# A change to a kernel

A Trainium2 kernel in raw Bass. Each change is traced through the code before it is run; then its result is given, and at the end why.

## The inputs

From the reference program:

~~~python
D_MODEL = 1024
BATCH = 1
SEQ = 128
DEPTH = 2
DEC_BATCH = 1
DEC_SEQ = 256
PAST_LEN = 128
GRID_W = 64
A_HEADS = 4
A_DH = 64
A_DV = 128
B_HEADS = 8
B_DH = 64
NA_ROWS = 8
NA_COLS = 16
C_HEADS = 4
C_DK = 64
C_DV = 128
RET_CHUNK = 128
N_BRANCH = 3
N_EXPERTS = 16
EXPERT_FF = 1024
EC_FACTOR = 2
ROPE_BASE = 10000.0
EPS = 1e-6
Q_BLOCK = 128
NEG_INF = -1e30
A_QK = A_HEADS * 2 * A_DH
A_V = A_HEADS * A_DV
B_W = B_HEADS * B_DH
C_QK = C_HEADS * C_DK
C_V = C_HEADS * C_DV
D_IN = 2 * A_QK + A_V + 3 * B_W + 2 * C_QK + 2 * C_V + N_BRANCH * D_MODEL
kernel_name = 'hybrid_diffusion_trunk_step'
~~~

The reference program's inputs, by name, type and shape:

~~~text
x_prompt: float32 [1, 128, 1024]
x_sample: float32 [1, 256, 1024]
cache_a_k: float32 [1, 2, 128, 4, 2, 64]
cache_a_v: float32 [1, 2, 128, 4, 128]
cache_b_k: float32 [1, 2, 128, 8, 64]
cache_b_v: float32 [1, 2, 128, 8, 64]
state_c_fwd: float32 [1, 2, 4, 64, 128]
state_c_bwd: float32 [1, 2, 4, 64, 128]
c: float32 [1, 1024]
c_ctx: float32 [1024]
w_mod: float32 [2, 1024, 6144]
b_mod: float32 [2, 6144]
norm_mix: float32 [2, 1024]
norm_ffn: float32 [2, 1024]
w_in: float32 [2, 1024, 7680]
diff_lambda: float32 [2, 4, 64]
diff_norm: float32 [2, 512]
na_rpb: float32 [2, 8, 15, 31]
ret_decay: float32 [2, 2, 4]
ret_norm: float32 [2, 512]
w_proj_a: float32 [2, 512, 1024]
w_proj_b: float32 [2, 512, 1024]
w_proj_c: float32 [2, 512, 1024]
w_out: float32 [2, 1024, 1024]
w_router: float32 [2, 1024, 16]
w_exp_gate: float32 [2, 16, 1024, 1024]
w_exp_up: float32 [2, 16, 1024, 1024]
w_exp_down: float32 [2, 16, 1024, 1024]
norm_final: float32 [1024]
~~~

## The kernel

This version passes the check below. Parts that the changes do not touch are left out, as marked.

~~~python
import math
from contextlib import ExitStack
import numpy as np
import concourse.bass as bass
from concourse import mybir
F32 = mybir.dt.float32
ALU = mybir.AluOpType
ACT = mybir.ActivationFunctionType
AX_X = mybir.AxisListType.X
P = 128
D = 1024
KD = D // P
NBLK = 3
T = NBLK * P
CTX = slice(0, P)
LAT = slice(P, T)
DEPTH = 2
GRID_W = 64
HEADS_A = 4
HEADS_B = 8
HEADS_C = 4
RPB_ROWS, RPB_COLS = 15, 31
NE = 16
CAP_CTX = 2 * P // NE
CAP_LAT = 2 * (T - P) // NE
HALF = P // 2
QUAD = 4
QUADS = NE // QUAD
SLOTS = 32
ROWS = CAP_LAT + CAP_CTX
EPS = 1e-6
SCALE = 64 ** -0.5
NEG = -1e30
SLAB = 512
# ... lines 35 to 42 stand in the diff
for _name, _width in (("ident", P), ("ones", P), ("eps", 1), ("one", 1), ("rot", P), ("cos", 2 * P), ("sin", 2 * P),
                      ("below", P), ("above", P), ("is_below", P), ("is_above", P),
                      ("since", P), ("until", P), ("k_until", 1), ("k_since", 1),
                      ("slot", SLOTS), ("window", GRID_W), ("gather_experts", NE)):
# ... lines 47 to 91 left out
    layer = np.zeros((DEPTH, 2), np.float32)
    for l in range(DEPTH):
        lam_init = 0.8 - 0.6 * math.exp(-0.3 * l)
        layer[l] = lam_init, 1.0 - lam_init
    return t, layer
def build(nc, x_in, cvec, cache_kT, cache_v, state_in_dram, w_mod, layer_vectors, layer_scalars,
# ... lines 98 to 102 left out
    with ctx:
# ... lines 104 to 109 left out
        modT_all = sb("modT", [P, DEPTH, 48, 2])
        mod_columns = sb("mod_columns", [P, 12 * 32])
        scale_mix_all = sb("scale_mix", [P, DEPTH, KD, 2])
# ... lines 113 to 115 left out
        square_mem = sb("square", [P, T + SLAB])
        square = square_mem[:, 0:2 * T].rearrange("p (u t) -> p u t", u=2)
        rs = sb("rs", [P, T])
        tmp = sb("tmp", [P, 2, T])
# ... lines 120 to 124 left out
        probsT = wide_cols[:, KD * T + 2048 + 4 * T:KD * T + 2048 + 8 * T].rearrange("p (a b t) -> p a b t", a=2, b=2)
# ... lines 126 to 147 left out
        def c_(name):
            a, b = CONST_AT[name]
            return const[:, a:b]
        ident = c_("ident")
        ones = c_("ones")
# ... lines 153 to 155 left out
        v_rows = dense[:, 24 * T:24 * T + 9 * SLAB].rearrange("p (m b e) -> p m b e", m=3, b=NBLK)
# ... lines 157 to 161 left out
        bias = [bias0, bias1]
# ... lines 163 to 166 left out
        kc_cols = kcT[:].rearrange("p c t -> p (c t)")
# ... lines 168 to 172 left out
        sum_sq = tmp[:, 0, :]
        h_rows = hT[:].rearrange("p k t -> p (k t)").rearrange("p (b d) -> p b d", b=NBLK)
# ... lines 175 to 187 left out
        xgT_by_slot = xgT[:, 0:KD * QUAD * ROWS].rearrange("p (k s) -> p k s", s=ROWS)
        assert 4096 + KD * QUAD * ROWS + 16 == DENSE - 8192
        pick = tmp[:, 0, :].rearrange("p (b e s) -> p b e s", b=NBLK, e=QUAD)
# ... lines 191 to 200 left out
        left = square[:, 0, :]
        chosen = square[:, 1, :]
        place = tmp[:, 0, :]
        psum = ctx.enter_context(nc.psum_tensor("psum", [P, 8, SLAB], F32))
        Z = [0, 1]
        S = [2, 3]
        TR = [4, 7]
        O = [5, 6]
        H_BANKS = Z + S + O
        XG = [Z[0], Z[1], O[0]]
        SC = [Z[0], Z[1], O[0], O[1]]
        def sem(name, per_layer=0):
            s = ctx.enter_context(nc.semaphore(name))
            counts.append((s, per_layer))
            return s
        counts = []
        def from_layer(layer):
            def at(s, n):
                return layer * [k for other, k in counts if other is s][0] + n
            return at
        slab_in = [sem(f"slab_in{i}") for i in range(RING)]
        slab_rest = [sem(f"slab_rest{i}") for i in range(RING)]
        expert_in = [sem(f"expert_in{i}") for i in range(EXPERT_BUFFERS)]
        chain_in = [sem(f"chain_in{i}") for i in range(CHAIN_MODS)]
# ... lines 225 to 227 left out
        const_in_sb = sem("const_in_sb")
# ... lines 229 to 235 left out
        z_read = sem("z_read")
# ... lines 237 to 255 left out
        nsum = sem("nsum", 2)
        rs_ready = sem("rs_ready", 2)
        mod1_ready = sem("mod1_ready", 1)
        mod2_ready = sem("mod2_ready", 1)
        mod3_ready = sem("mod3_ready", 1)
        norm_mul = sem("norm_mul", 2 * KD)
        h_act = sem("h_act", KD)
        h_dve = sem("h_dve", KD)
        rot_full = sem("rot_full", 8)
        rope_done = sem("rope_done", 8)
        ko_st = sem("ko_st", 32)
        v_stored = sem("v_stored", 32)
        bias_ready = sem("bias_ready", 2)
        s_full = sem("s_full", 24)
# ... lines 270 to 313 left out
        hr_tr = sem("hr_tr", 2 * NBLK)
        hr_ev = sem("hr_ev", 2 * NBLK)
        rows_zero = sem("rows_zero", 3)
# ... lines 317 to 325 stand in the diff
        pgT_read = sem("pgT_read", QUADS)
        gate_h = sem("gate_h", 2 * NE)
        up_h = sem("up_h", 2 * NE)
        silu_ready = sem("silu_ready", NE)
        hid_ready = sem("hid_ready", NE)
        down_full = sem("down_full", 2 * NE)
        down_act = sem("down_act", NE)
        down_dve = sem("down_dve", NE)
        sc_full = sem("sc_full", KD * QUADS)
        sc_read = sem("sc_read", KD * QUADS)
        V, A_, G, M = nc.vector, nc.scalar, nc.gpsimd, nc.tensor
        def chain(eng, s):
# ... lines 338 to 344 left out
        def transpose(out, in_):
            n = in_.shape[0]
            return M.matmul(out, in_, ident[0:n, 0:n], start=True, stop=True, is_transpose=True)
        UNITS = 12
        A_STEPS = UNITS + 2
        Z_FIRST = 11
# ... lines 351 to 353 left out
                    + [(5, j, "rows") for j in range(NBLK)]
                    + [(6, j, "T") for j in range(4)] + [(7, j, "rows") for j in range(NBLK)]
                    + [(8, j, "T") for j in range(4)])
# ... lines 357 to 376 stand in the diff
            for n in range(1, len(m)):
                steps += [("modT",) + m[n - 1], ("mod",) + m[n]]
            return steps + [("modT",) + m[-1]]
        CHAIN_FILL = [chain_fill(l) for l in range(DEPTH)]
        FILL = [x for l in range(DEPTH) for x in START_FILL[l] + [("z", l, g) for g in range(Z_FIRST)]
                + [y for step in A_FILL[l] + B_FILL[l] for y in step] + CHAIN_FILL[l]]
# ... lines 383 to 395 stand in the diff
                 + [x for b in range(3) for x in (("w_in", 9 + 2 * b), ("branch", b), ("w_in", 10 + 2 * b))] + [("w_out", 0), ("w_out", 1)]
                 for l in range(DEPTH)]
        def landed(l, n):
            before = sum(len([m for m in range(len(SLABS[k])) if m % RING == n % RING]) for k in range(l))
            return 16 * (before + n // RING + 1)
# ... lines 401 to 451 left out
        with nc.Block() as block:
            @block.sync
            def _(sp):
                def load_slab(layer, n):
                    to, of = slab_into(layer, n), slab_source(layer, n)
                    half = to.shape[1] // 2
# ... lines 458 to 466 left out
                for layer in range(DEPTH):
# ... lines 468 to 472 left out
                    EARLY = 3
                    def buffer_free(i):
# ... lines 475 to 483 left out
                        else:
                            wait_slab_free(sp, layer, SLABS[layer].index(FREED_LAST[(3, 5, 6, 7).index(i)]))
                    first_w_in = len(START_MODS[layer])
                    early_at = [SLABS[layer].index(x) for x in (("w_in", 13), ("branch", 2), ("w_in", 14))]
                    for n in range(first_w_in if layer == 0 else 0, len(SLABS[layer])):
                        if n == (first_w_in + 1 if layer == 0 else RING):
                            if layer == 0:
                                sp.dma_start(const[:, CONST_HEAD:], const_in[:, CONST_HEAD:]).then_inc(const_in_sb, 16)
                                sp.dma_start(final_gain[:], norm_final).then_inc(const_in_sb, 16)
                            else:
                                sp.wait_ge(chunk_ready, layer)
                                sp.wait_ge(sc_full, layer * KD * QUADS)
                            sp.dma_start(layer_rows[:], bass.AP(layer_scalars.tensor, layer_scalars.offset + layer * 266, [[0, P], [1, 266]])).then_inc(small_in, 16)
                            sp.dma_start(kcT[:], cache_kT[layer]).then_inc(keys_in, 16)
                        if n == first_w_in + 3:
# ... lines 499 to 501 left out
                            for b in range(2):
                                sp.dma_start(bias[b], rpb_bias[layer, b]).then_inc(bias_in, 16)
                        if n in early_at:
                            buffer_free(early_at.index(n))
                            load_expert(early_at.index(n))
                        if n >= RING:
                            wait_slab_free(sp, layer, n - RING)
                        else:
                            signal, count = expert_used(layer - 1, last_in_buffer(ring_position(layer - 1, n % RING)))
                            sp.wait_ge(signal, count)
                        load_slab(layer, n)
# ... lines 513 to 519 stand in the diff
                        elif i < EXPERT_BUFFERS:
                            buffer_free(i)
                        else:
                            signal, count = expert_used(layer, i - EXPERT_BUFFERS)
# ... lines 524 to 532 left out
            def _(pool):
                link = chain(pool, pool_link)
                pool.wait_ge(const_in_sb, 32)
                for layer in range(DEPTH):
# ... lines 537 to 543 left out
                    for b in bias:
                        rows = b.rearrange("p h (r c) -> p (h r) c", c=GRID_W)
                        G.tensor_tensor(rows, rows, c_("window").unsqueeze(1).to_broadcast([P, 32, GRID_W]), ALU.add).then_inc(bias_ready, 1)
# ... lines 547 to 552 left out
                    G.memset(xgT[:, KD * QUAD * ROWS:KD * QUAD * ROWS + 16], 0.0).then_inc(rows_zero, 1)
            @block.tensor
            def _(pe):
                pe.wait_ge(c_ready, 1)
# ... lines 557 to 573 stand in the diff
                    def mod_slab(l, j):
                        f = f_of("mod", l, j)
                        if (l, j) in CHAIN[layer]:
                            c = CHAIN[layer].index((l, j))
                            pe.wait_ge(chain_in[c], 16 * (layer + 1))
# ... lines 579 to 585 stand in the diff
                            for q in range(4):
                                k = 4 * half + q
                                last = M.matmul(psum[32 * q:32 * q + 32, bank, :], silu_c[:, k, :], w[:, k, :],
                                                start=half == 0, stop=half == 1)
                        last.then_inc(z_full, 1)
                    def mod_transposed(l, j):
# ... lines 592 to 598 stand in the diff
                        n = SLABS[l].index(("w_in", slab))
                        f = f_of("z", l, g)
                        if j == 0:
                            first_half_here(n)
                        bank = bank_free(f)
                        cols = slice(j * P, (j + 1) * P)
                        for k in range(KD):
# ... lines 606 to 611 left out
                            else:
                                last = M.matmul(psum[:, bank, :], hT[:, k, cols], ring[:, n % RING, k, :], start=k == 0, stop=k == KD - 1)
                        last.then_inc(z_full, 1)
                    def a_norm(l, t):
                        f = f_of("norm", l, t)
                        pe.wait_ge(a_sq, at(a_sq, t + 1))
                        M.matmul(psum[:, bank_free(f), 0:T], ones, square[:, t % 2, :], start=True, stop=True).then_inc(z_full, 1)
# ... lines 619 to 624 stand in the diff
                        M.matmul(psum[:, S[c % 2], 0:2 * P], c_("rot"), zT[:, ROTATED[c], LAT], start=True, stop=True).then_inc(rot_full, 1)
                    def fill(step):
                        for kind, l, i in step:
# ... lines 628 to 640 stand in the diff
                            rotated(g - 2)
                    pe.wait_ge(keys_in, at(keys_in, 16))
                    pe.wait_ge(rope_done, at(rope_done, 8))
                    pe.wait_ge(values_in, at(values_in, 16))
                    def scores(n):
                        mixer, u = divmod(n, UNITS)
# ... lines 647 to 659 left out
                    def probs_transposed(n):
                        mixer, u = divmod(n, UNITS)
# ... lines 662 to 671 left out
                    def values(n):
                        mixer, u = divmod(n, UNITS)
# ... lines 674 to 738 left out
                    def c_att(h):
                        c, i = divmod(h, 2)
                        part = slice(64 * i, 64 * i + 64)
# ... lines 742 to 747 left out
                    def c_out(h):
                        c, i = divmod(h, 2)
                        part = slice(64 * i, 64 * i + 64)
# ... lines 751 to 829 left out
                    pe.wait_ge(z_read, f_of(*CHAIN_FILL[layer][2]) + 1)
# ... lines 831 to 841 left out
                    for b in range(NBLK):
                        last = transpose(psum[:, TR[0], b * NE:(b + 1) * NE], place[0:NE, b * P:(b + 1) * P])
                    last.then_inc(slots_tr, 1)
                    pe.wait_ge(hr_ev, at(hr_ev, 2 * NBLK))
                    def gather(quad):
                        pe.wait_ge(pick_ready, at(pick_ready, quad + 1))
                        if quad == 0:
# ... lines 849 to 869 stand in the diff
                                    last = M.matmul(psum[HALF * half:HALF * (half + 1), bank, :], lhsT(k),
                                                    w[:, kk, half * SLAB:(half + 1) * SLAB], start=k == 0, stop=k == KD - 1)
                            last.then_inc(signal, 1)
                    def gathered_chunk(expert):
                        def chunk(k):
                            at = (k * QUAD + expert % QUAD) * ROWS
# ... lines 876 to 884 stand in the diff
                    def up_product(expert):
                        if expert >= 1:
                            pe.wait_ge(hid_ready, at(hid_ready, expert))
                        product(expert, 2, S[1], up_h, gathered_chunk(expert))
                    def hidden_transposed(expert):
                        pe.wait_ge(hid_ready, at(hid_ready, expert + 1))
                        if expert >= 1:
                            pe.wait_ge(ht_read, at(ht_read, expert))
# ... lines 893 to 895 left out
                    def down_product(expert):
                        pe.wait_ge(ht_read, at(ht_read, expert + 1))
                        if expert >= 1:
                            pe.wait_ge(down_act, at(down_act, expert))
                            pe.wait_ge(down_dve, at(down_dve, expert))
                        product(expert, 4, TR[1], down_full, lambda k: hidT[:, k % 4, k // 4, :])
                    def picks_transposed(quad):
                        pe.wait_ge(pick_g_ready, at(pick_g_ready, quad + 1))
                        if quad >= 1:
                            pe.wait_ge(sc_read, at(sc_read, KD * quad))
# ... lines 906 to 908 left out
                    def scatter(quad):
                        pe.wait_ge(down_act, at(down_act, QUAD * (quad + 1)))
                        pe.wait_ge(down_dve, at(down_dve, QUAD * (quad + 1)))
# ... lines 912 to 918 stand in the diff
                            if n >= 4:
                                pe.wait_ge(sc_read, at(sc_read, KD * quad + n - 3))
                            cols = slice((n % 4) * P, (n % 4 + 1) * P)
                            M.matmul(psum[:, SC[n % 4], CTX], out_ctx[n // 4][:, cols], pick_gT[:, CTX], start=True, stop=True)
                            M.matmul(psum[:, SC[n % 4], LAT], out_lat[n // 4][:, cols], pick_gT[:, LAT], start=True, stop=True).then_inc(sc_full, 1)
# ... lines 924 to 929 left out
                    for e in range(NE):
# ... lines 931 to 942 left out
                        if e + 1 < NE:
                            up_product(e + 1)
# ... lines 945 to 953 stand in the diff
                def squares(layer, mixer):
                    at = from_layer(layer)
                    first = mixer * KD
                    for k in range(KD):
                        if mixer:
                            sc.wait_ge(w_read, at(w_read, k + 1))
                        elif layer:
                            sc.wait_ge(sc_read, at(sc_read, 0) - KD + k + 1)
                        if first + k >= 2:
                            sc.wait_ge(sq_used, at(sq_used, first + k - 1))
                        A_.activation(square[:, k % 2, :], xT[:, k, :], ACT.Square).then_inc(sq_ready, 1)
# ... lines 965 to 970 left out
                for layer in range(DEPTH):
                    at = from_layer(layer)
                    modT, scale_mix, scale_ffn = modT_all[:, layer], scale_mix_all[:, layer], scale_ffn_all[:, layer]
                    def inverse_rms(bank, n):
                        sc.wait_ge(nsum, at(nsum, n))
                        link(A_.activation(rs[:], psum[:, bank, 0:T], ACT.Ln, scale=1.0 / D, bias=c_("eps")))
                        A_.activation(rs[:], rs[:], ACT.Exp, scale=-0.5).then_inc(rs_ready, 1)
                    def modulate(mixer, scale, shift):
                        for k in range(KD):
                            if k not in DVE_MODULATES[mixer]:
                                sc.wait_ge(norm_mul, at(norm_mul, mixer * KD + k + 1))
                                for g, cols in enumerate((CTX, LAT)):
                                    last = A_.activation(hT[:, k, cols], hT[:, k, cols], ACT.Identity,
                                                         bias=modT[:, shift + k, g:g + 1], scale=scale[:, k, g:g + 1])
                                last.then_inc(h_act, 1)
                    def read_mod(l, j):
                        f = f_of("mod", l, j)
# ... lines 988 to 999 stand in the diff
                        f = f_of("z", l, g)
# ... lines 1001 to 1007 stand in the diff
                            A_.activation(zT[:, chunk, :], psum[:, Z[f % 2], 0:T], ACT.Copy, scale=s).then_inc(z_read, 1)
                    def read_norm(l, t):
                        f = f_of("norm", l, t)
# ... lines 1011 to 1013 left out
                        A_.activation(tmp[:, t % 2, :], psum[:, Z[f % 2], 0:T], ACT.Ln, scale=1.0 / P, bias=c_("eps")).then_inc(z_read, 1)
                        sc.wait_ge(z_read, f + 1)
                        A_.activation(tmp[:, t % 2, :], tmp[:, t % 2, :], ACT.Exp, scale=-0.5).then_inc(nrs, 1)
                    def read(step):
                        for kind, l, i in step:
# ... lines 1019 to 1029 stand in the diff
                    A_.activation(lamb[:, 2:4], lamb[:, 0:2], ACT.Exp).then_inc(lam_exp, 1)
                    sc.wait_ge(abs_ready, at(abs_ready, 1))
                    link(A_.activation(decay_t[:, 1], decay_t[:, 0], ACT.Exp, scale=-1.0))
                    A_.activation(decay_t[:, 2], decay_t[:, 1], ACT.Ln, bias=c_("one")).then_inc(ln_ready, 1)
# ... lines 1034 to 1038 left out
                    for d, (row, col) in enumerate((("since", "k_until"), ("until", "k_since"))):
                        for c in range(2):
                            for i in range(2):
                                part = slice(64 * i, 64 * i + 64)
# ... lines 1043 to 1045 left out
                    for i in range(2):
                        part = slice(64 * i, 64 * i + 64)
# ... lines 1048 to 1052 left out
                    sc.wait_ge(z_read, f_of("z", layer, 10) + 1)
                    sc.dma_start(new_av[layer], v_rows[:, 0, 0, :]).then_inc(v_stored, 16)
                    sc.dma_start(new_ak[layer], zT[:, AK:AK + 4, CTX]).then_inc(ko_st, 16)
                    def exps(n):
                        mixer, u = divmod(n, UNITS)
# ... lines 1058 to 1063 left out
                        for i in range(2):
                            dst = probs[:, n % 2, i, 0:keys]
                            last = A_.activation(dst, psum[:, S[i], 0:keys] if own else dst, ACT.Exp,
                                                 bias=small[:, n % 2, i:i + 1], scale=SCALE if own else 1.0,
# ... lines 1068 to 1075 left out
                    def read_o(n):
                        mixer, u = divmod(n, UNITS)
# ... lines 1078 to 1114 left out
                    for m in range(3 * KD):
                        if 2 <= m <= HEADS_C + 1:
                            h = m - 2
                            sc.wait_ge(ccen, at(ccen, h + 1))
                            A_.activation(square[:, h % 2, :], c_raw[:, h % 2, :], ACT.Square).then_inc(csq, 1)
                        if 3 <= m <= HEADS_C + 2:
# ... lines 1121 to 1124 left out
                            A_.activation(c_rs[:, h % 2, :], psum[:, TR[1], 0:T], ACT.Ln, scale=1.0 / P, bias=c_("eps")).then_inc(crs, 1)
                            sc.wait_ge(crs, at(crs, h + 1))
                            A_.activation(c_rs[:, h % 2, :], c_rs[:, h % 2, :], ACT.Exp, scale=-0.5).then_inc(crs_read, 1)
                        if 1 <= m <= HEADS_C:
# ... lines 1129 to 1132 left out
                            A_.activation(c_raw[:, h % 2, :], psum[:, O[h % 2], 0:T], ACT.Copy).then_inc(co_read, 1)
# ... lines 1134 to 1136 left out
                        A_.activation(gate_e[m % 2], psum[:, Z[1], 0:T], ACT.Exp, scale=-1.0).then_inc(gate_exp, 1)
# ... lines 1138 to 1145 left out
                    for n in range(2 * NBLK):
                        A_.activation(h_rows[:, n // 2, (n % 2) * 512:(n % 2 + 1) * 512], psum[:, H_BANKS[n], :], ACT.Copy).then_inc(hr_ev, 1)
                    read(CHAIN_FILL[layer][3:6])
                    sc.wait_ge(stored, at(stored, 32))
# ... lines 1150 to 1156 stand in the diff
                        sc.wait_ge(gate_h, at(gate_h, 2 * expert + 2))
                        if expert >= 1:
                            sc.wait_ge(hid_ready, at(hid_ready, expert))
                        A_.activation(act, psum[:, S[0], :], ACT.Silu).then_inc(silu_ready, 1)
                    late = CHAIN_FILL[layer][6:]
                    read_gathered(0)
                    silu(0)
                    read(late[0:3])
                    for e in range(NE):
# ... lines 1166 to 1173 stand in the diff
                        A_.activation(hidT.rearrange("p q h s -> p (q h s)"), psum[:, TR[0], :], ACT.Copy).then_inc(ht_read, 1)
                        if e == 0:
                            read(late[5:])
                        if nth == 2 and quad + 1 < QUADS:
                            read_gathered(quad + 1)
                        sc.wait_ge(down_full, at(down_full, 2 * e + 2))
# ... lines 1180 to 1188 stand in the diff
                then = chain(dve, dve_link)
                steps = [0, 0]
                def add_square(layer, mixer, k):
                    at = from_layer(layer)
                    first = mixer * KD
                    dve.wait_ge(sq_ready, at(sq_ready, first + k + 1))
                    if k:
                        dve.wait_ge(sq_used, at(sq_used, first + k))
                        V.tensor_tensor(sum_sq, sum_sq, square[:, k % 2, :], ALU.add).then_inc(sq_used, 1)
                    else:
                        V.tensor_copy(sum_sq, square[:, 0, :]).then_inc(sq_used, 1)
                def finish_mods(l, first, last):
                    dve.wait_ge(vec_in, 16)
                    dve.wait_ge(z_read, f_of("modT", l, last) + 1)
                    cols = slice(4 * first, 4 * (last + 1))
                    n = 4 * (last + 1 - first)
                    of = mod_columns[:, 32 * first:32 * (last + 1)].rearrange("p (c q g) -> p c g q", q=4, g=2)
                    then(V.reduce_sum(modT_all[:, l, cols, :], of, axis=AX_X))
                    then(V.tensor_tensor(modT_all[:, l, cols, :], modT_all[:, l, cols, :],
                                         vecT_all[:, l, cols].unsqueeze(2).to_broadcast([P, n, 2]), ALU.add))
                def finish_scale(l, out, rows, gain):
                    return V.scalar_tensor_tensor(out=out[:, l], in0=modT_all[:, l, rows, :], scalar=1.0,
                                                  in1=vecT_all[:, l, gain].unsqueeze(2).to_broadcast([P, KD, 2]), op0=ALU.add, op1=ALU.mult)
# ... lines 1212 to 1215 left out
                for layer in range(DEPTH):
                    at = from_layer(layer)
                    modT, scale_mix, scale_ffn, vecT = modT_all[:, layer], scale_mix_all[:, layer], scale_ffn_all[:, layer], vecT_all[:, layer]
                    def normed(mixer, is_modulated, scale, shift):
                        dve.wait_ge(rs_ready, at(rs_ready, 1 + mixer))
                        for k in range(KD):
                            V.tensor_tensor(hT[:, k, :], xT[:, k, :], rs[:], ALU.mult).then_inc(norm_mul, 1)
                        is_modulated()
                        for k in DVE_MODULATES[mixer]:
                            dve.wait_ge(norm_mul, at(norm_mul, mixer * KD + k + 1))
                            for g, cols in enumerate((CTX, LAT)):
                                last = V.tensor_scalar(hT[:, k, cols], hT[:, k, cols], scale[:, k, g:g + 1], modT[:, shift + k, g:g + 1],
# ... lines 1228 to 1236 stand in the diff
                        dve.wait_ge(const_in_sb, 32)
                    dve.wait_ge(small_in, at(small_in, 16))
                    dve.wait_ge(norm_mul, at(norm_mul, KD))
                    pairs = lam_rows.rearrange("p (a i) d -> p a i d", i=2)
                    prod = rs[:, 0:P].rearrange("p (a d) -> p a d", a=2)
# ... lines 1242 to 1253 left out
                    for c in range(8):
# ... lines 1255 to 1259 left out
                        V.tensor_tensor(zT[:, ROTATED[c], LAT], zT[:, ROTATED[c], LAT], tmp[:, c % 2, 0:2 * P], ALU.add).then_inc(rope_done, 1)
                    def row_max(n):
                        mixer, u = divmod(n, UNITS)
# ... lines 1263 to 1280 left out
                    def normalise(n):
                        mixer, u = divmod(n, UNITS)
# ... lines 1283 to 1398 left out
                    def then_of(part, ins):
                        steps[part] += 1
                        ins.then_inc(top_link[part], 1)
                    def wait_for(part):
                        if steps[part]:
                            dve.wait_ge(top_link[part], steps[part])
                    for r in range(CAP_LAT // 8):
                        for part, (cols, cap) in enumerate(parts):
                            if r < cap // 8:
                                wait_for(part)
                                then_of(part, V.max(best[rows, 8 * part:8 * part + 8], left[rows, cols]))
                        for part, (cols, cap) in enumerate(parts):
                            if r < cap // 8:
                                wait_for(part)
                                then_of(part, V.match_replace(left[rows, cols], best[rows, 8 * part:8 * part + 8], left[rows, cols], -1.0))
                    for part, (cols, cap) in enumerate(parts):
                        wait_for(part)
                        then_of(part, V.tensor_scalar(chosen[rows, cols], left[rows, cols], 0.0, None, ALU.is_lt))
                    for part, (cols, cap) in enumerate(parts):
                        wait_for(part)
                        then_of(part, V.tensor_tensor_scan(place[rows, cols], chosen[rows, cols], chosen[rows, cols], 0.0, ALU.add, ALU.max))
                    for part, (cols, cap) in enumerate(parts):
                        wait_for(part)
                        V.tensor_tensor(place[rows, cols], place[rows, cols], chosen[rows, cols], ALU.mult).then_inc(slots_ready, 1)
                    dve.wait_ge(slots_tr, at(slots_tr, 1))
                    V.tensor_copy(slot_of, psum[:, TR[0], 0:NBLK * NE].rearrange("p (b e) -> p b e", b=NBLK)).then_inc(slots_ev, 1)
                    dve.wait_ge(slots_ev, at(slots_ev, 1))
                    dve.wait_ge(rows_zero, at(rows_zero, 3))
                    def choose(quad):
# ... lines 1428 to 1442 stand in the diff
                        if expert >= 1:
                            dve.wait_ge(ht_full, at(ht_full, expert))
                        V.tensor_tensor(hid, act, psum[:, S[1], :], ALU.mult).then_inc(hid_ready, 1)
                    def residual(quad):
                        for n in range(KD):
# ... lines 1448 to 1451 left out
                            last.then_inc(sc_read, 1)
# ... lines 1453 to 1457 left out
                    for e in range(NE):
                        quad, nth = divmod(e, QUAD)
# ... lines 1460 to 1469 stand in the diff
                            if quad + 1 < QUADS:
                                choose(quad + 1)
                        if e + 1 < NE:
                            gated(e + 1)
                        if nth == 2 and quad + 1 < QUADS:
# ... lines 1475 to 1490 left out
def kernel(**inputs):
# ... lines 1492 to 1507 left out
    bias = _np.zeros((DEPTH, 2, P, HEADS_B, 4, GRID_W), _np.float32)
# ... lines 1509 to 1553 left out
~~~

## The check

Each version is built for the chip and then run in the instruction-level simulator with its race detector on. The run must end, and the outputs must be finite and agree with the reference within bounds. A version can fail by a data race, a semaphore race, a deadlock, NaN or inf, wrong values, a read of memory that it has not written, or a refusal by the build. The simulator fills memory that was never written with NaN and refuses most reads of bytes that still belong to an earlier tile.

## Change 1, to the kernel above

~~~diff
--- before.py
+++ after.py
@@ -35,8 +35,8 @@
 RING = 4
 EXPERT_SLABS = 6
 EXPERT_BUFFERS = 9
-CHAIN_MODS = 6
-DVE_MODULATES = ((0, 2, 3, 5, 6), (2, 4, 7))
+CHAIN_MODS = 3
+DVE_MODULATES = ((6, 7), (6, 7))
 DENSE = 3 * KD * SLAB + 1552
 CONST_AT = {}
 _at = 0
@@ -317,9 +317,9 @@
         cg_exp = sem("cg_exp", 1)
         pick_ready = sem("pick_ready", QUADS)
         pick_g_ready = sem("pick_g_ready", QUADS)
-        xg_full = sem("xg_full", 3 * QUADS)
+        xg_full = sem("xg_full", 4 * QUADS)
         xg_act = sem("xg_act", 2 * QUADS)
-        xg_dve = sem("xg_dve", QUADS)
+        xg_dve = sem("xg_dve", 2 * QUADS)
         ht_full = sem("ht_full", NE)
         ht_read = sem("ht_read", NE)
         pgT_full = sem("pgT_full", QUADS)
@@ -357,20 +357,22 @@
         EXPERT_ORDER = ([(0, s) for s in range(4)]
                         + [x for e in range(NE) for x in [(e + 1, s) for s in range(4) if e + 1 < NE] + [(e, 4), (e, 5)]])
         assert len(EXPERT_ORDER) == NE * EXPERT_SLABS
-        START_MODS = [[0, 1, 2, 3], [4, 5]]
-        DENSE_MODS = [[4, 5, 6, 7, 8, 9], [6, 7, 8, 9]]
-        CHAIN = [[(0, 10), (0, 11), (1, 0), (1, 1), (1, 2), (1, 3)], [(1, 10), (1, 11)]]
+        START_MODS = [[0, 1, 2, 3], [2, 3]]
+        DENSE_MODS = [[4, 5, 6, 7, 8, 9, 11], [4, 5, 6, 7, 8, 9]]
+        CHAIN = [[(0, 10), (1, 0), (1, 1)], [(1, 10), (1, 11)]]
         START_FILL = [[("mod", 0, 0), ("mod", 0, 1), ("modT", 0, 0), ("mod", 0, 2), ("modT", 0, 1), ("mod", 0, 3), ("modT", 0, 2), ("modT", 0, 3)],
-                      [("mod", 1, 4), ("mod", 1, 5), ("modT", 1, 4), ("modT", 1, 5)]]
+                      [("mod", 1, 2), ("modT", 1, 2), ("mod", 1, 3), ("modT", 1, 3)]]
         A_FILL = [[[("z", l, Z_FIRST + t)] for t in range(14)] for l in range(DEPTH)]
         def dense_mods(l):
             m = DENSE_MODS[l]
             steps = [[("mod", l, m[0]), ("mod", l, m[1])]]
             for n in range(1, len(m)):
                 steps.append([("modT", l, m[n - 1])] + ([("mod", l, m[n + 1])] if n + 1 < len(m) else [("modT", l, m[n])]))
-            return steps + [[]] * (6 - len(steps))
-        B_FILL = [[[("norm", l, t), ("z", l, 25 + t)] for t in range(4)] + [[("z", l, 25 + t)] for t in range(4, 8)] + dense_mods(l)
+            return [[]] * (A_STEPS - 7 - len(steps)) + steps
+        B_FILL = [[[("norm", l, t), ("z", l, 25 + t)] for t in range(4)] + [[("z", l, 25 + t)] for t in range(4, 7)]
+                  + [([("z", l, 32)] if t == 0 else []) + step for t, step in enumerate(dense_mods(l))]
                   for l in range(DEPTH)]
+        assert all(len(steps) == A_STEPS for steps in B_FILL)
         def chain_fill(l):
             m = CHAIN[l]
             steps = [("mod",) + m[0]]
@@ -383,13 +385,18 @@
         def f_of(kind, l, i):
             return FILL.index((kind, l, i))
         DENSE_FILLERS = [f_of("mod", l, 10) for l in range(DEPTH)]
+        def filler_bank(f):
+            return (S if FILL[f] in START_FILL[1] else Z)[f % 2]
         ALL_FILLERS = [f_of(*CHAIN_FILL[l][-1]) + 1 for l in range(DEPTH)]
         def mod_rows(l, j):
-            if (l, j) in CHAIN[0] + CHAIN[1]:
-                return kc_cols[:, (j % 2) * SLAB:(j % 2 + 1) * SLAB]
+            chain = CHAIN[0] + CHAIN[1]
+            if (l, j) in chain:
+                u = chain.index((l, j)) % 2
+                return kc_cols[:, u * SLAB:(u + 1) * SLAB]
             if j in START_MODS[l]:
-                return probsT.rearrange("p a b t -> p (a b t)")[:, (j % 2) * SLAB:(j % 2 + 1) * SLAB]
-            return (square, tmp)[j % 2].rearrange("p u t -> p (u t)")[:, 0:SLAB]
+                u = START_MODS[l].index(j) % 2
+                return probsT.rearrange("p a b t -> p (a b t)")[:, u * SLAB:(u + 1) * SLAB]
+            return (square, tmp)[DENSE_MODS[l].index(j) % 2].rearrange("p u t -> p (u t)")[:, 0:SLAB]
         def mod_parts(j):
             return mod_columns[:, 32 * j:32 * j + 32]
         SLABS = [[("mod", j) for j in START_MODS[l]] + [("w_in", j) for j in range(9)] + [("mod", j) for j in DENSE_MODS[l]]
@@ -513,7 +520,7 @@
                     for c, (l, j) in enumerate(CHAIN[layer]):
                         buffer_free(CHAIN_AT[c])
                         sp.dma_start(whole_slab(BUFFERS[layer][CHAIN_AT[c]]), w_mod[l, j]).then_inc(chain_in[c], 16)
-                    for i in range(EARLY, NE * EXPERT_SLABS):
+                    for i in [6, 3, 7, 8, 4, 5] + list(range(EXPERT_BUFFERS, NE * EXPERT_SLABS)):
                         if i in CHAIN_AT[0:len(CHAIN[layer])]:
                             l, j = CHAIN[layer][CHAIN_AT.index(i)]
                             sp.wait_ge(z_full, f_of("mod", l, j) + 1)
@@ -557,17 +564,17 @@
                 pe.wait_ge(head_in, 16)
                 for layer in range(DEPTH):
                     at = from_layer(layer)
-                    def first_half_here(n):
-                        pe.wait_ge(slab_in[n % RING], landed(layer, n))
-                    def second_half_here(n):
-                        pe.wait_ge(slab_rest[n % RING], landed(layer, n))
-                    def slab_here(n):
-                        first_half_here(n)
-                        second_half_here(n)
+                    def first_half_here(n, l=layer):
+                        pe.wait_ge(slab_in[n % RING], landed(l, n))
+                    def second_half_here(n, l=layer):
+                        pe.wait_ge(slab_rest[n % RING], landed(l, n))
+                    def slab_here(n, l=layer):
+                        first_half_here(n, l)
+                        second_half_here(n, l)
                     def bank_free(f):
                         if f >= 2:
                             pe.wait_ge(z_read, f - 1)
-                        return Z[f % 2]
+                        return filler_bank(f)
                     def norm_sum(bank, n):
                         pe.wait_ge(sq_used, at(sq_used, n))
                         M.matmul(psum[:, bank, 0:T], ones, sum_sq, start=True, stop=True).then_inc(nsum, 1)
@@ -579,7 +586,7 @@
                             w = whole_slab(BUFFERS[layer][CHAIN_AT[c]])
                         else:
                             n = SLABS[l].index(("mod", j))
-                            slab_here(n)
+                            slab_here(n, l)
                             w = ring[:, n % RING]
                         bank = bank_free(f)
                         for half in range(2):
@@ -592,7 +599,7 @@
                         f = f_of("modT", l, j)
                         pe.wait_ge(z_read, max(f_of("mod", l, j) + 1, f - 1))
                         for c in range(4):
-                            last = transpose(psum[:, Z[f % 2], c * P:(c + 1) * P], mod_rows(l, j)[:, c * P:(c + 1) * P])
+                            last = transpose(psum[:, filler_bank(f), c * P:(c + 1) * P], mod_rows(l, j)[:, c * P:(c + 1) * P])
                         last.then_inc(z_full, 1)
                     def z_group(l, g):
                         slab, j, kind = Z_GROUPS[g]
@@ -619,6 +626,7 @@
                     def rotated(c):
                         pe.wait_ge(z_read, f_of("z", layer, c) + 1)
                         if c == 0:
+                            pe.wait_ge(const_in_sb, 32)
                             pe.wait_ge(rs_ready, at(rs_ready, 1))
                         if c >= 2:
                             pe.wait_ge(rope_done, at(rope_done, c - 1))
@@ -628,13 +636,12 @@
                             {"mod": mod_slab, "modT": mod_transposed, "z": z_group, "norm": a_norm}[kind](l, i)
                     if layer == 0:
                         fill(START_FILL[0][:3])
-                        norm_sum(S[0], KD)
+                        norm_sum(TR[0], KD)
                         fill(START_FILL[0][3:])
-                        pe.wait_ge(const_in_sb, 32)
                     else:
-                        pe.wait_ge(sc_read, at(sc_read, 0) - 2)
-                        fill(START_FILL[layer])
-                        norm_sum(S[0], KD)
+                        fill(START_FILL[layer][1:3])
+                        norm_sum(TR[0], KD)
+                        fill(START_FILL[layer][3:])
                     for g in range(Z_FIRST):
                         z_group(layer, g)
                         if g >= 2 and g - 2 < 8:
@@ -849,21 +856,25 @@
                             pe.wait_ge(z_read, f_of(*CHAIN_FILL[layer][0:6][-1]) + 1)
                         if quad >= 2:
                             pe.wait_ge(sc_read, at(sc_read, KD * (quad - 1)))
-                        for k in range(KD):
-                            for b in (1, 2):
-                                last = M.matmul(psum[:, XG[k // 4], (k % 4) * P:(k % 4 + 1) * P], h_rows[:, b, k * P:(k + 1) * P],
-                                                pick[:, b].rearrange("p e s -> p (e s)"), start=b == 1, stop=b == 2)
-                            if k % 4 == 3:
-                                last.then_inc(xg_full, 1)
-                        for k in range(KD):
-                            last = M.matmul(psum[:, XG[2], k * HALF:(k + 1) * HALF], h_rows[:, 0, k * P:(k + 1) * P],
-                                            pick[:, 0, :, 0:CAP_CTX], start=True, stop=True)
-                        last.then_inc(xg_full, 1)
+                        for half in range(2):
+                            chunks = range(4 * half, 4 * half + 4)
+                            for k in chunks:
+                                for b in (1, 2):
+                                    last = M.matmul(psum[:, XG[half], (k % 4) * P:(k % 4 + 1) * P], h_rows[:, b, k * P:(k + 1) * P],
+                                                    pick[:, b].rearrange("p e s -> p (e s)"), start=b == 1, stop=b == 2)
+                            last.then_inc(xg_full, 1)
+                            for k in chunks:
+                                last = M.matmul(psum[:, XG[2], k * HALF:(k + 1) * HALF], h_rows[:, 0, k * P:(k + 1) * P],
+                                                pick[:, 0, :, 0:CAP_CTX], start=True, stop=True)
+                            last.then_inc(xg_full, 1)
                     def product(expert, s0, bank, signal, lhsT):
                         for s in (s0, s0 + 1):
                             i = EXPERT_ORDER.index((expert, s))
                             w = BUFFERS[layer][i % EXPERT_BUFFERS]
                             pe.wait_ge(expert_in[i % EXPERT_BUFFERS], expert_landed(layer, i))
+                            if expert % QUAD == 0 and s < 2:
+                                pe.wait_ge(xg_act, at(xg_act, 2 * (expert // QUAD) + s + 1))
+                                pe.wait_ge(xg_dve, at(xg_dve, 2 * (expert // QUAD) + s + 1))
                             for kk in range(KD // 2):
                                 k = (s % 2) * (KD // 2) + kk
                                 for half in range(2):
@@ -876,9 +887,6 @@
                             return xgT[:, at:at + HALF]
                         return chunk
                     def gate_product(expert):
-                        if expert % QUAD == 0:
-                            pe.wait_ge(xg_act, at(xg_act, 2 * (expert // QUAD + 1)))
-                            pe.wait_ge(xg_dve, at(xg_dve, expert // QUAD + 1))
                         if expert >= 1:
                             pe.wait_ge(silu_ready, at(silu_ready, expert))
                         product(expert, 0, S[0], gate_h, gathered_chunk(expert))
@@ -912,7 +920,7 @@
                         pe.wait_ge(pgT_read, at(pgT_read, quad + 1))
                         if quad + 1 < QUADS:
                             pe.wait_ge(xg_act, at(xg_act, 2 * (quad + 2)))
-                            pe.wait_ge(xg_dve, at(xg_dve, quad + 2))
+                            pe.wait_ge(xg_dve, at(xg_dve, 2 * (quad + 2)))
                         if quad == 0:
                             pe.wait_ge(z_read, ALL_FILLERS[layer])
                         for n in range(KD):
@@ -945,9 +953,13 @@
                         if nth == 2 and quad + 1 < QUADS:
                             gather(quad + 1)
                         down_product(e)
+                    if layer + 1 < DEPTH:
+                        pe.wait_ge(silu_ready, at(silu_ready, NE))
+                        pe.wait_ge(hid_ready, at(hid_ready, NE))
+                        fill(START_FILL[layer + 1][0:1])
                     scatter(QUADS - 1)
                 pe.wait_ge(sq_used, 2 * KD * DEPTH + KD)
-                M.matmul(psum[:, S[0], 0:T], ones, sum_sq, start=True, stop=True).then_inc(nsum, 1)
+                M.matmul(psum[:, TR[0], 0:T], ones, sum_sq, start=True, stop=True).then_inc(nsum, 1)
             @block.scalar
             def _(sc):
                 link = chain(sc, act_link)
@@ -988,12 +1000,12 @@
                         sc.wait_ge(z_full, f + 1)
                         if j == DENSE_MODS[l][0] and (l, j) not in CHAIN[layer]:
                             sc.wait_ge(a_done, at(a_done, 4))
-                        A_.activation(mod_rows(l, j), psum[:, Z[f % 2], :], ACT.Copy).then_inc(z_read, 1)
+                        A_.activation(mod_rows(l, j), psum[:, filler_bank(f), :], ACT.Copy).then_inc(z_read, 1)
                     def read_modT(l, j):
                         f = f_of("modT", l, j)
                         sc.wait_ge(z_full, f + 1)
                         A_.activation(mod_parts(j).rearrange("p (c q g) -> p c q g", c=4, q=4),
-                                      psum[:, Z[f % 2], :].rearrange("p (c q w) -> p c q w", c=4, q=4)[:, :, :, 0:2],
+                                      psum[:, filler_bank(f), :].rearrange("p (c q w) -> p c q w", c=4, q=4)[:, :, :, 0:2],
                                       ACT.Copy).then_inc(z_read, 1)
                     def read_z(l, g):
                         slab, j, kind = Z_GROUPS[g]
@@ -1001,7 +1013,7 @@
                         sc.wait_ge(z_full, f + 1)
                         if kind == "rows":
                             mixer = {2: 0, 5: 1, 7: 2}[slab]
-                            A_.activation(v_rows[:, mixer, j, :], psum[:, Z[f % 2], :], ACT.Copy).then_inc(z_read, 1)
+                            A_.activation(v_rows[:, mixer, j, :], psum[:, filler_bank(f), :], ACT.Copy).then_inc(z_read, 1)
                         else:
                             chunk = {0: AQ, 1: AK, 3: BQ, 4: BK, 6: CQ, 8: CG}[slab] + j
                             s = SCALE if chunk in (CK, CK + 1) else 1.0
@@ -1019,11 +1031,12 @@
                             {"mod": read_mod, "modT": read_modT, "z": read_z, "norm": read_norm}[kind](l, i)
                     if layer == 0:
                         read(START_FILL[0][:3])
-                        inverse_rms(S[0], 1)
+                        inverse_rms(TR[0], 1)
                         read(START_FILL[0][3:])
                     else:
-                        read(START_FILL[layer])
-                        inverse_rms(S[0], 1)
+                        read(START_FILL[layer][1:3])
+                        inverse_rms(TR[0], 1)
+                        read(START_FILL[layer][3:])
                     sc.wait_ge(mod1_ready, at(mod1_ready, 1))
                     modulate(0, scale_mix, 0)
                     sc.wait_ge(lam_sum, at(lam_sum, 1))
@@ -1150,7 +1163,7 @@
                     A_.preload_act_table(ACT.Silu)
                     def read_gathered(quad):
                         for part in range(2):
-                            sc.wait_ge(xg_full, at(xg_full, 3 * quad + part + 1))
+                            sc.wait_ge(xg_full, at(xg_full, 4 * quad + 2 * part + 1))
                             A_.activation(xgT_by_slot[:, 16 * part:16 * (part + 1), 0:CAP_LAT],
                                           psum[:, XG[part], :].rearrange("p (k s) -> p k s", s=CAP_LAT), ACT.Copy).then_inc(xg_act, 1)
                     def silu(expert):
@@ -1166,8 +1179,6 @@
                         quad, nth = divmod(e, QUAD)
                         if e + 1 < NE:
                             silu(e + 1)
-                        else:
-                            A_.preload_act_table_set("natural_log_exp_and_others")
                         if e == 0:
                             read(late[3:5])
                         sc.wait_ge(ht_full, at(ht_full, e + 1))
@@ -1180,9 +1191,13 @@
                         for half in range(2):
                             last = A_.activation(out_lat[half][SLOTS * nth:SLOTS * (nth + 1)], psum[HALF * half:HALF * half + CAP_LAT, TR[1], :], ACT.Copy)
                         last.then_inc(down_act, 1)
+                        if e == NE - 1:
+                            A_.preload_act_table_set("natural_log_exp_and_others")
+                    if layer + 1 < DEPTH:
+                        read(START_FILL[layer + 1][0:1])
                     squares(layer + 1, 0)
                 sc.wait_ge(nsum, 2 * DEPTH + 1)
-                link(A_.activation(rs[:], psum[:, S[0], 0:T], ACT.Ln, scale=1.0 / D, bias=c_("eps")))
+                link(A_.activation(rs[:], psum[:, TR[0], 0:T], ACT.Ln, scale=1.0 / D, bias=c_("eps")))
                 A_.activation(rs[:], rs[:], ACT.Exp, scale=-0.5).then_inc(rs_ready, 1)
             @block.vector
             def _(dve):
@@ -1228,9 +1243,8 @@
                                                        ALU.mult, ALU.add)
                             last.then_inc(h_dve, 1)
                     def first_modulation():
-                        if layer == 0:
-                            finish_mods(0, 0, 3)
-                            finish_scale(0, scale_mix_all, slice(8, 16), slice(48, 56)).then_inc(mod1_ready, 1)
+                        finish_mods(layer, 0, 3)
+                        finish_scale(layer, scale_mix_all, slice(8, 16), slice(48, 56)).then_inc(mod1_ready, 1)
                         dve.wait_ge(mod1_ready, at(mod1_ready, 1))
                     normed(0, first_modulation, scale_mix, 0)
                     if layer == 0:
@@ -1428,15 +1442,17 @@
                         experts = slice(QUAD * quad, QUAD * (quad + 1))
                         shape = [P, NBLK, QUAD, SLOTS]
                         if quad:
-                            dve.wait_ge(xg_full, at(xg_full, 3 * quad))
+                            dve.wait_ge(xg_full, at(xg_full, 4 * quad))
                             dve.wait_ge(pgT_full, at(pgT_full, quad))
                         V.tensor_tensor(pick, c_("slot").unsqueeze(1).unsqueeze(1).to_broadcast(shape),
                                         slot_of[:, :, experts].unsqueeze(3).to_broadcast(shape), ALU.is_equal).then_inc(pick_ready, 1)
                         dve.wait_ge(pick_ready, at(pick_ready, quad + 1))
                         V.tensor_tensor(pick_g, pick, aff[:, :, experts].unsqueeze(3).to_broadcast(shape), ALU.mult).then_inc(pick_g_ready, 1)
                     def read_gathered(quad):
-                        dve.wait_ge(xg_full, at(xg_full, 3 * quad + 3))
-                        V.tensor_copy(xgT_by_slot[:, :, CAP_LAT:ROWS], psum[:, XG[2], :].rearrange("p (k s) -> p k s", s=CAP_CTX)).then_inc(xg_dve, 1)
+                        for part in range(2):
+                            dve.wait_ge(xg_full, at(xg_full, 4 * quad + 2 * part + 2))
+                            V.tensor_copy(xgT_by_slot[:, 16 * part:16 * (part + 1), CAP_LAT:ROWS],
+                                          psum[:, XG[2], 256 * part:256 * (part + 1)].rearrange("p (k s) -> p k s", s=CAP_CTX)).then_inc(xg_dve, 1)
                     def gated(expert):
                         dve.wait_ge(silu_ready, at(silu_ready, expert + 1))
                         dve.wait_ge(up_h, at(up_h, 2 * expert + 2))
@@ -1460,10 +1476,8 @@
                         if nth == 0 and quad:
                             residual(quad - 1)
                         if e == 1:
+                            dve.wait_ge(z_read, ALL_FILLERS[layer])
                             finish_mods(layer, 10, 11)
-                            if layer + 1 < DEPTH:
-                                finish_mods(layer + 1, 0, 3)
-                                finish_scale(layer + 1, scale_mix_all, slice(8, 16), slice(48, 56)).then_inc(mod1_ready, 1)
                         if nth == 1:
                             dve.wait_ge(pgT_full, at(pgT_full, quad + 1))
                             V.tensor_copy(pick_gT, psum[:, SC[3], 0:T]).then_inc(pgT_read, 1)
~~~

### Trace

1. The diff, in order.
- `CHAIN_MODS` goes from 6 to 3. `DVE_MODULATES` goes from `((0, 2, 3, 5, 6), (2, 4, 7))` to `((6, 7), (6, 7))`.
- `xg_full` has stride 4*QUADS, `xg_dve` 2*QUADS.
- Mod lists: START, DENSE and CHAIN are redistributed; `B_FILL` is repacked with an assert.
- `filler_bank` puts `START_FILL[1]` in banks 2 and 3. `mod_rows` picks its half by list index.
- SP loads expert slabs 6,3,7,8,4,5 before the rest.
- PE: slab waits take `l`; `const_in_sb` moves into `rotated`; the norm sum goes to `TR[0]` (bank 4); the `sc_read` wait before the start fill goes.
- `gather` runs in two halves, with context columns of bank 5 in both. `product` waits on `xg_act` and `xg_dve` per slab.
- The first filler of layer 1 runs before the last `scatter`.
- ACT and DVE follow: table preload moved, `first_modulation` finishes mods in both layers, `read_gathered` in two parts, a wait on `ALL_FILLERS`.

2. `B_FILL` lengths. Layer 0 has seven dense mods, so `dense_mods` gives 7 steps and 14-7-7 = 0 empty ones; 4+3+7 = 14. Layer 1 has six mods, 6 steps and one empty; again 14. Groups z 25 to 31 fill steps 0 to 6, and z 32 joins step 7. The assert holds and each group appears once.

3. Mod coverage. Layer 0: 0-3 start, 4-9 and 11 dense, 10 chain. Layer 1: 0 and 1 in the chain of layer 0, 2 and 3 start, 4-9 dense, 10 and 11 chain. None is missing. Mod 11 of layer 0 is now transposed before mod 10, so waiting for modT 11 alone would not cover 10; `dve.wait_ge(z_read, ALL_FILLERS[layer])` closes that.

4. Row buffers. Chain indices give u = 0,1,0,1,0. Mod (1,1) reuses u=0 after modT (0,10), which is earlier on PE; ACT waits for `z_full` of the later mod first. The Trainium skill (TensorE page) states matmuls complete in program order, so the transpose has read the rows. The dense list alternates the same way: mod 6 follows modT 4.

5. Could banks 2 and 3 still be live when mod (1,2) is computed? Before the fill, PE waits `silu_ready` and `hid_ready` for NE experts, the last readers of S[0] and S[1]. The second mod lands in the bank of the first, whose read `z_read` covers. Those banks are free.

6. Removed wait `sc_read - 2`. The layer 1 z groups write Z banks that `scatter` used. Before them PE issues `norm_sum(TR[0], KD)`, which waits `sq_used`; DVE adds squares after `sq_ready`; ACT's squares wait `sc_read` up to all 32 of layer 0. The chain of waits orders Z reuse. `TR[0]` was last read under `ht_read`, which `down_product` awaited, and `rotated(0)` waits `rs_ready` before going on. Whether `probsT` shares bytes with an array that the last scatter still reads depends on lines left out.

7. `chain_fill(0)` now has 6 entries; `[3:6]` is modT(1,0), mod(1,1), modT(1,1), and `late` is empty. Layer 1 already had four entries, so empty slices are handled. The SP order 6,3,7,8,4,5 covers 3 to 8 once. Each chain wait concerns a mod that precedes the expert products, so no cycle shows there; `CHAIN_AT` is left out.

8. `gather`: half 0 writes context columns 0:256 of XG[2] = bank 5 and increments `xg_full` to 2. DVE waits `4 * quad + 2 * part + 2` = 2, then copies those columns. PE meanwhile continues to bank 1 and then to columns 256:512 of bank 5, with no wait on `xg_dve` between. Is this closed by disjoint columns? Not on the chip: the Trainium skill (PSUM page) says a TensorE write and a VectorE read of one bank and quadrant collide even at disjoint columns. An actual overlap needs DVE's copy to be running when those writes start, so it depends on timing. This is an open fault, in layer 0's expert phase.

9. `DVE_MODULATES` and its counters. Declarations, untouched by the diff: `h_act = sem("h_act", KD)` and `h_dve = sem("h_dve", KD)`. `from_layer` computes `layer * 8 + n` for both. The increments: `normed` does `last.then_inc(h_dve, 1)` once per k in `DVE_MODULATES[mixer]`; `modulate` increments `h_act` once per other k. Each runs for mixers 0 and 1 in a layer.

10. Before the change: DVE 5+3 = 8 per layer, ACT 3+5 = 8 per layer, both equal to KD. After: DVE 2+2 = 4, ACT 6+6 = 12. The declared stride of 8 now matches neither.

11. Values in layer 1. At the end of layer 0, `h_dve` is 4 and `h_act` 12. Layer 1's first normalisation brings `h_dve` to 6. A wait through `at` for the first DVE chunk of layer 1 asks for 8+1 = 9. The final total after both layers is only 8, so no wait of that form in layer 1 can ever be met. For `h_act`, the first layer 1 target is 9, already passed at 12, so such a wait would also release too early.

12. Are there such waits? The z products read `hT[:, k, cols]`, whose chunks 6 and 7 only DVE modulates; their waits are in the omitted lines 606 to 611. The declared per-layer stride is there for `at`. If a layer 0 wait for the whole of the second norm is written with KD as its count, it asks `h_dve` for 8 with 4 available and stops even before the expert phase. If counts derive from `DVE_MODULATES`, layer 0 passes and the stop is at layer 1's first z group needing chunk 6. Either way PE stalls; at the layer 1 stop ACT and DVE then wait on `z_full` and `rot_full`.

13. Weighing. The stride mismatch starves a wait on every schedule. The bank 5 overlap is possible and, if layer 0 gets that far and the detector counts bank sharing, would be met earlier. The certain fault ranks first: the forecast is a hang on `h_dve`, with the bank conflict as the main alternative.

Verdict before the run: it deadlocks (chance of passing: 4 in 100).

### Result

The version failed with a data race.

~~~text
PsumBankConflict: PSUM bank conflict (core 0): DVE READ(psum) and the earlier PE WRITE(psum) both use PSUM bank 5, partitions 0-31, and nothing orders them: the earlier instruction is PE instruction #1179 and engine DVE is only synchronized with PE instructions through #1169.
Prior Instruction I-2285 :  PE Matmult out=[dt.float32@psum_set+2880:[[4096, 128], [1, 64]]] in=[dt.float32@tmp_set:[[768, 128], [32, 4], [1, 16]], dt.float32@hT_set+640:[[3072, 128], [1, 128]]] start_tensor_calc=True stop_tensor_calc=True tile_size=(128, 128) tile_position=(0, 0) 
Current Instruction I-8650 : DVE TensorCopy wait:S[xg_full]>=2 out=[dt.float32@dense_set+4128:[[13840, 128], [48, 16], [1, 16]]] in=[dt.float32@psum_set+2560:[[4096, 128], [1, 256]]]  update:S[xg_dve]++1
~~~

## Trying a fix

Step 8 found this: PE #1179 writes bank 5 from column 320, context chunk 5 of half 1, while DVE's copy behind xg_full>=2 reads columns 0:256. PE must await xg_dve. The stride slip of steps 9 to 11 is mended too.

~~~diff
--- before.py
+++ after.py
@@ -260,6 +260,6 @@
         mod3_ready = sem("mod3_ready", 1)
         norm_mul = sem("norm_mul", 2 * KD)
-        h_act = sem("h_act", KD)
-        h_dve = sem("h_dve", KD)
+        h_act = sem("h_act", 2 * KD - sum(len(m) for m in DVE_MODULATES))
+        h_dve = sem("h_dve", sum(len(m) for m in DVE_MODULATES))
         rot_full = sem("rot_full", 8)
         rope_done = sem("rope_done", 8)
@@ -864,4 +864,6 @@
                                                     pick[:, b].rearrange("p e s -> p (e s)"), start=b == 1, stop=b == 2)
                             last.then_inc(xg_full, 1)
+                            if half:
+                                pe.wait_ge(xg_dve, at(xg_dve, 2 * quad + 1))
                             for k in chunks:
                                 last = M.matmul(psum[:, XG[2], k * HALF:(k + 1) * HALF], h_rows[:, 0, k * P:(k + 1) * P],
~~~

DVE's first copy depends only on half 0, so PE's wait for 2 * quad + 1 closes no cycle and orders the bank 5 accesses. The strides become 12 and 4, equal to the increments per layer, so layer 1 targets can be met. The risk lies in left-out waits on the modulated chunks, and in layer 1's early filler, whose probsT rows and ring slab the run has not reached. Chance of passing: 74 in 100.

The patched version passed the check.

The pass confirms that awaiting `xg_dve` orders both halves' use of bank 5, which cures the fault; the patched version was not run on a chip. It gives up the overlap of DVE's first copy with half 1's context matmuls. The stride hunk was not tested alone. The forecast's "depends only on half 0" is too narrow: the copy also follows the earlier work in DVE's queue. In the later quads that includes `gated(e + 1)`, which awaits `up_h`; PE issues `up_product(e + 1)` before `gather(quad + 1)`, so this closes no cycle either.

## Why change 1 failed

The Trainium skill's PSUM page gives the rule: TensorE and VectorE must not be in one bank and quadrant together, even at disjoint columns.

The kernel before the change issued all eight context chunks before the increment that DVE awaited with `3 * quad + 3`, so no context write of that quad was left when the copy began.

A chip would be harmed whenever the accesses overlap in time: that page describes `PSUM_COLLISION` with status 1004 and mostly wrong data for the reader. Whether this copy would overlap those writes is not run on hardware.

The trace in hindsight. Step 13 went wrong. Step 8 had found the exact pair, then said that it "depends on timing", and step 13 demoted it below the stride fault. The check reports accesses that "nothing orders", so a missing wait suffices. It was also earlier: quad 0 of layer 0 comes before any layer 1 wait on `h_dve`, and every layer 0 `at` value has a zero layer term.

Step 12 says "Either way PE stalls" and offers a layer 0 stop on a count of KD. Omitted waits cannot carry that, and the failing run refutes that stop by reaching the gather, which follows layer 0's second norm.

The arithmetic of steps 9 to 11 holds: 12 and 4 increments per layer against a stride of 8. The layer 1 result of that mismatch is not run, because the patched version mends the strides together with the missing wait: 16 - 4 = 12 for `h_act` and 2 + 2 = 4 for `h_dve`.

To carry over. When one semaphore increment after a whole PSUM bank is split so that a reader starts at half, check that the producer's remaining writes go to another bank or another 32-partition quadrant, or wait for that reader. Rank an unordered pair in an early phase above a starved wait in a later one.
